# A change to a kernel

A Trainium2 kernel in raw Bass. Each change is traced through the code before it is run; then its result is given, and at the end why.

## The inputs

From the reference program:

~~~python
D_MODEL = 2048
BATCH = 1
SEQ = 256
DEPTH = 1
CTX_LEN = 256
GRID_W = 64
ATTN_HEADS = 8
ATTN_HEAD_DIM = 64
ATTN_VALUE_DIM = 2 * ATTN_HEAD_DIM
ATTN_WIDTH = ATTN_HEADS * ATTN_VALUE_DIM
QK_WIDTH = 2 * ATTN_HEADS * ATTN_HEAD_DIM
ROPE_THETA = 10000.0
Q_BLOCK = 128
POOL_WINDOWS = (2, 4, 8, 16)
POOL_GROUPS = len(POOL_WINDOWS)
POOL_WIDTH = D_MODEL // 2
POOL_GROUP_DIM = POOL_WIDTH // POOL_GROUPS
N_BRANCHES = 2
D_FF = 4 * D_MODEL
EPS = 1e-6
Q_OFF = 0
K_OFF = Q_OFF + QK_WIDTH
V_OFF = K_OFF + QK_WIDTH
P_OFF = V_OFF + ATTN_WIDTH
G_OFF = P_OFF + POOL_WIDTH
IN_WIDTH = G_OFF + N_BRANCHES * D_MODEL
DEPTH_2 = 2
N_MIXERS = 3
HEAD_DIM = 64
ROPE_DIM = HEAD_DIM // 4
ROPE_THETA_2 = 500000.0
NORM_EPS = 1e-5
A_HEADS = D_MODEL // HEAD_DIM
A_KV_HEADS = A_HEADS // 8
A_GROUP = A_HEADS // A_KV_HEADS
A_WIDTH = A_HEADS * HEAD_DIM
A_KV_WIDTH = A_KV_HEADS * HEAD_DIM
A_IN = 2 * A_WIDTH + 2 * A_KV_WIDTH
A_WINDOW = 128
A_QBLOCK = 128
B_HEADS = D_MODEL // HEAD_DIM
def setup_inputs(seed=0):
    out = dict(first_inputs(seed))
    for name, value in second_inputs(seed + 1).items():
        if name != "x":
            out[name + "_2"] = value
    return out
def setup_inputs(seed=0):
    import zlib
    import numpy as np
    out = dict(_drawn_inputs(seed))
    spreads = {}
    factors = {'q_norm_w': 4.414,
     'k_norm_w': 3.638,
     'lambda_q1': 8.0,
     'lambda_q2': 3.935,
     'norm_w_2': 8.0,
     'final_norm_w_2': 2.784,
     'a_sinks_2': 8.0,
     'b_cmp_k_pos_2': 8.0,
     'b_cmp_k_w1_2': 3.632,
     'b_cmp_k_w2_2': 3.637,
     'b_cmp_v_pos_2': 6.603}
    for name, (base, spread) in spreads.items():
        noise = np.random.default_rng([zlib.crc32(name.encode()), seed]).standard_normal(out[name].shape)
        drawn = base * np.exp(spread * noise) if base else spread * noise
        out[name] = __import__('jax').numpy.asarray(drawn.astype(out[name].dtype))
    for name, factor in factors.items():
        out[name] = (out[name] * factor).astype(out[name].dtype)
    return out
~~~

## The kernel

This version passes the check below. Parts that the changes do not touch are left out, as marked.

~~~python
from contextlib import ExitStack
import concourse.bass as bass
import concourse.mybir as mybir
import numpy as np
F32, F32R, I32 = mybir.dt.float32, mybir.dt.float32r, mybir.dt.int32
ACT = mybir.ActivationFunctionType
ALU = mybir.AluOpType
AX = mybir.AxisListType
P = 128
D = 2048
KT = D // P
NW = 512
UK = 4
L = 256
T = L // P
HEADS1, VD = 8, 128
W1 = 1024
EPS1, EPS2 = 1e-6, 1e-5
LAM_INIT = 0.8 - 0.6
HD = 64
KVG = 4
HG = 8
NC = 15
NEG = -1.0e30
# ... lines 25 to 29 left out
UNIT, GROUP = {}, {}
UNITS = _g = 0
for _name, _nu, _ng in PHASES:
    UNIT[_name], GROUP[_name] = UNITS, _g
    UNITS, _g = UNITS + _nu, _g + _ng
FRONT = [("u", 0), ("u", 1), ("k", 0), ("k", 1), ("q", 0), ("q", 1), ("v", 0), ("v", 1)]
FRONT_COLS = {"q": 0, "k": W1, "v": 2 * W1, "u": 3 * W1}
FRONT_CONDITIONS = (1, 1, 2, 2, 2, 0, 0, 0)
FRONT_PRODUCTS = [(b, rows) for b, (name, _) in enumerate(FRONT) for rows in range(2 if name in "kv" else 1)]
CONDITIONS1 = 8
COND = {"front": 0, "att": 32, "up": 64, "wo": 80}
CONDITIONS_FIRST = 8
CONDITIONS_AT = [n for _ in range(3) for n in FRONT_CONDITIONS] + 8 * [0] + 64 * [1]
LOADS = CONDITIONS_FIRST * ["mod"]
for _u in range(UNITS):
# ... lines 45 to 51 stand in the diff
for _name, _nb in BUILDS:
    BUILD[_name] = _b
    _b += _nb
RMS = {"rows": 0, "att1": 1, "mlp": 25, "a": 26, "b": 27, "final": 28}
# ... lines 56 to 64 left out
V_NORM1, V_NORM2, V_NORM_A, V_NORM_B, V_POOL, V_SUBLN, V_KPOS, V_VPOS, V_END = 0, 16, 32, 48, 64, 72, 73, 89, 105
# ... lines 66 to 70 left out
def dit_kernel(nc, a, out):
    ctx = ExitStack()
    sb = lambda n, s, d=F32: ctx.enter_context(nc.sbuf_tensor(n, s, d))
    sem = lambda n: ctx.enter_context(nc.semaphore(n))
    v3 = lambda ap, n: ap.rearrange("p (t n) -> p t n", n=n)
# ... lines 76 to 78 left out
    xhi = sb("xhi", [P, KT, L], F32R)
    xlo = sb("xlo", [P, KT, L], F32R)
# ... lines 81 to 83 left out
    with nc.sbuf_tensor("front", [P, 8192], F32), nc.sbuf_tensor("ghi", [P, KT, L], F32R) as ghi, \
# ... lines 85 to 90 left out
    res, rows, big = arena[:, 0:4096], arena[:, 4096:8192], arena[:, 8192:16384]
    res3, rows3 = v3(res, D), v3(rows, D)
    ident = sb("ident", [P, P])
    cols1 = sb("cols1", [P, P])
    cols2 = sb("cols2", [P, V_END])
# ... lines 96 to 113 left out
    rcos, rsin = v3(big[:, 2816:3200], HD), v3(big[:, 3200:3584], HD)
    posf, ang, angk, invf = (v3(big[:, 3584 + 16 * n:3600 + 16 * n], ROT) for n in range(4))
    scale_ctx, shift_ctx = big[:, 3648:3664], big[:, 3664:3680]
    junk = big[:, 4096:6144]
    qk6 = v3(qkv[:, 0:6144], W1)
    v1 = v3(qkv[:, 6144:10240], W1)
    u_rows = v3(big[:, 6144:8192], W1)
    front_out = {("q", 0): qk6[:, 0:2], ("k", 0): qk6[:, 2:4], ("k", 1): qk6[:, 4:6], ("v", 0): v1[:, 0:2], ("v", 1): v1[:, 2:4],
                 ("u", 0): u_rows}
    gates = v3(big, 2 * D)
    dT = v3(res[:, 2048:4096], L)
# ... lines 125 to 133 stand in the diff
    slab = v3(rows[:, 1024:1792], P)
    slabT = rows[:, 2304:3072]
    orow, osq = v3(rows[:, 3840:4096], VD), rows[:, 3200:3328]
    modrow2 = rows[:, 3328:3840]
    upa, upb = v3(res[:, 0:1024], NW), v3(res[:, 1024:2048], NW)
    yacc = v3(big[:, 0:4096], D)
    ga_b, gm_b = qkv[:, 4096:6144], qkv[:, 6144:8192]
    modrow3 = qkv[:, 8192:8704]
    hid = v3(rows[:, 0:2048], W1)
    q2, z2 = v3(big[:, 0:4096], D), v3(big[:, 4096:8192], D)
# ... lines 144 to 148 left out
    mean_o, rstd_o = silu_c[:, 0, 14:15], silu_c[:, 0, 15:16]
# ... lines 150 to 186 left out
    acc = ctx.enter_context(nc.psum_tensor("acc", [P, 4, NW], F32))
    turn = ctx.enter_context(nc.psum_tensor("turn", [P, 2, NW], F32))
    aux = ctx.enter_context(nc.psum_tensor("aux", [P, 2, NW], F32))
    aux_flat = aux[:, :, :].rearrange("p b n -> p (b n)")
    turn_flat = turn[:, :, :].rearrange("p b n -> p (b n)")
    raw_in = [sem(f"raw_in{i}") for i in range(4)]
    hi_ready, lo_ready = sem("hi_ready"), sem("lo_ready")
    units_used, cond_used, shared_done = sem("units_used"), sem("cond_used"), sem("shared_done")
    acc_freed = sem("acc_freed")
    turned = sem("turned")
    hi_rounded, xt_ready = sem("hi_rounded"), sem("xt_ready")
    act_chain, dve_chain = sem("act_chain"), sem("dve_chain")
    params_in, setup_turned, cols_ready = sem("params_in"), sem("setup_turned"), sem("cols_ready")
    silu_exp, modw_ready = sem("silu_exp"), sem("modw_ready")
    sumsq_ready, mean_ready, rstd_ready = sem("sumsq_ready"), sem("mean_ready"), sem("rstd_ready")
    normed, normed_act = sem("normed"), sem("normed_act")
    modcol_ready, modcol_taken = sem("modcol_ready"), sem("modcol_taken")
    modrow_ready, bias_in, c_in, rows_in = sem("modrow_ready"), sem("bias_in"), sem("c_in"), sem("rows_in")
    cond_ready, lam_done, sin_arg, sin_done = sem("cond_ready"), sem("lam_done"), sem("sin_arg"), sem("sin_done")
    lam_sum, half_set = sem("lam_sum"), sem("half_set")
    pool_in, pooled, pooled_copied = sem("pool_in"), sem("pooled"), sem("pooled_copied")
    slab_ready, slab_turned, slabT_ready = sem("slab_ready"), sem("slab_turned"), sem("slabT_ready")
# ... lines 209 to 214 stand in the diff
    weighted, final_act, final_dve = sem("weighted"), sem("final_act"), sem("final_dve")
    masks_in, roped, dup_ready, norm_set = (sem(n) for n in ("masks_in", "roped", "dup_ready", "norm_set"))
    flat_turned, flat_copied, norm_turned, norm_copied = (sem(n) for n in (
        "flat_turned", "flat_copied", "norm_turned", "norm_copied"))
    scored, topped, sink_set, exped, weighed, summed, round_summed, taken, gate_tanh, o_ready, o_hi = (sem(n) for n in (
        "scored", "topped", "sink_set", "exped", "weighed", "summed", "round_summed", "taken", "gate_tanh", "o_ready", "o_hi"))
    probs_turned = sem("probs_turned0"), sem("probs_turned1")
    probsT_ready = sem("probsT_act"), sem("probsT_dve")
    cmp_scored, cmp_topped, cmp_exped, cmp_weighed, cmp_pT_ready, v_wide_ready = (sem(n) for n in (
        "cmp_scored", "cmp_topped", "cmp_exped", "cmp_weighed", "cmp_pT_ready", "v_wide_ready"))
    cmp_w_in, blk_ready, hid_ready = (sem(n) for n in ("cmp_w_in", "blk_ready", "hid_ready"))
    gelu_x, gelu_arg, gelu_tanh, gelu_done, hT_turned, hT_ready, cmp_out, cmp_stored = (sem(n) for n in (
        "gelu_x", "gelu_arg", "gelu_tanh", "gelu_done", "hT_turned", "hT_ready", "cmp_out", "cmp_stored"))
    gated, fin_in, out_sent = sem("gated"), sem("fin_in"), sem("out_sent")
    def front_destination(p):
        b, rows = FRONT_PRODUCTS[p % 12]
        name, j = FRONT[b]
        return front_out[name, rows][:, :, j * NW:(j + 1) * NW]
    def front_done(eng, p):
        (quarter, n) = divmod(p, 12)
        b, rows = FRONT_PRODUCTS[n]
# ... lines 236 to 238 left out
        else:
            eng.wait_ge(units_used, 2 * (8 * quarter + b) + 2)
    def chained(eng, signal):
        count = [0, 0]
        def link(ins, i=None):
# ... lines 244 to 256 left out
    def _(sp):
        count = {"load": 0, "plain": 0, "mod": 0}
        def load(kind, src, narrow=False):
# ... lines 260 to 269 left out
            sp.dma_start(to, src.rearrange("(k p) n -> p k n", p=P)).then_inc(raw_in[n % 4], 16)
# ... lines 271 to 280 left out
        def load_unit(src, narrow=False):
# ... lines 282 to 297 left out
                c0 = FRONT_COLS[name] + j * NW
                load_unit(a["w_in"][quarter * 512:(quarter + 1) * 512, c0:c0 + NW])
        for h in range(HEADS1):
            for k in range(4):
# ... lines 302 to 308 stand in the diff
                load_unit(a["w_o"][k * 512:(k + 1) * 512, j * NW:(j + 1) * NW])
        for e in range(8):
            for n in range(2):
                for k in range(4):
                    load_unit(a["w_ff1"][k * 512:(k + 1) * 512, e * W1 + n * NW:e * W1 + (n + 1) * NW])
            for n in range(4):
                for k in range(2):
                    load_unit(a["w_ff2"][e * W1 + k * 512:e * W1 + (k + 1) * 512, n * NW:(n + 1) * NW])
        column_blocks(a["a_w_in"], 1, c0=D)
        column_blocks(a["a_w_in"], 4)
        column_blocks(a["a_w_in"], 4, c0=D + 2 * KVG * HD)
# ... lines 320 to 333 left out
    def _(pool):
# ... lines 335 to 352 left out
        for dst, src in small:
            slow = {"allow_slow_non_contiguous": True} if dst.dtype == I32 else {}
            pool.dma_start(dst, src, **slow).then_inc(params_in, 16)
        pool.wait_ge(half_set, 1)
        def root_of_output(n, i=None):
            pool.wait_ge(mean_ready, plus(n + 1, 3, i))
            pool.tensor_tensor(rstd_o, mean_o, neghalf[:, 0:1], ALU.pow).then_inc(rstd_ready, 1)
        def root(n, width, i=None, per=0):
# ... lines 361 to 368 stand in the diff
            root_of_output(RMS["att1"] + 2, h)
            root_of_output(RMS["att1"] + 3, h)
# ... lines 371 to 377 stand in the diff
        pool.wait_ge(acc_freed, GROUP["wo"])
        pool.dma_start(res3, a["x"].rearrange("(t p) n -> p t n", p=P)).then_inc(x_in, 16)
        root(RMS["mlp"], 2)
        pool.wait_ge(xt_ready, BUILD["hidden"])
# ... lines 382 to 410 left out
    def _(act):
# ... lines 412 to 414 left out
        def split_halves(first, n, i=None, per=0, loads=0):
            loads = loads or per
            for k, half in ((h // 2, h % 2) for h in range(first, first + n)):
                if k < UNITS:
# ... lines 419 to 421 left out
                    if k >= 2:
                        act.wait_ge(units_used, plus(2 * k - 3 + half, 2 * per, i))
                    on = slice(half * UK // 2, (half + 1) * UK // 2)
                    act.activation(whi[:, k % 2, on], raw[:, n % 4, on], ACT.Copy).then_inc(hi_ready, 1)
        def split(u, n, i=None, per=0, loads=0):
            split_halves(2 * u, 2 * n, i, per, loads)
        def group_done(last, i=None, per=0):
            act.wait_ge(units_used, plus(2 * last + 2, 2 * per, i))
        def banks(g):
            return acc[:, 2 * (g % 2):2 * (g % 2) + 2, :]
        def build(g, k, dst, scale=None, shift=None, i=None, per=0):
            bank = turn[:, g % 2, :]
            act.wait_ge(turned, plus(g + 1, per, i))
            out2 = dst[:, k:k + 2, :].rearrange("p k n -> p (k n)")
            if scale is None:
                act.activation(out2, bank, ACT.Copy).then_inc(hi_rounded, 1)
            elif shift is None:
                for n in range(2):
                    ins = act.activation(dst[:, k + n, :], bank[:, n * L:(n + 1) * L], ACT.Copy, scale=scale(k + n))
                ins.then_inc(hi_rounded, 1)
            else:
                if g % 8 >= 2:
                    act.wait_ge(xt_ready, g - 1)
                for n in range(2):
                    ins = act.activation(mtmp[:, g % 2, n * L:(n + 1) * L], bank[:, n * L:(n + 1) * L],
                                         ACT.Identity, scale=scale(k + n), bias=shift(k + n))
                link(ins)
                act.activation(out2, mtmp[:, g % 2, :], ACT.Copy).then_inc(hi_rounded, 1)
        act.dma_start(ident[:, :], a["c_ident"]).then_inc(c_in, 16)
# ... lines 451 to 454 left out
        act.activation(cols1[:, :], aux[:, 0, 0:P], ACT.Copy).then_inc(cols_ready, 1)
# ... lines 456 to 458 left out
        for i in range(4):
            if i > 0:
                act.wait_ge(sumsq_ready, i)
            act.activation(junk, arena[:, i * D:(i + 1) * D], ACT.Square, accum_out=lam[:, 4 + i:5 + i]).then_inc(sumsq_ready, 1)
        def copy_front_condition(m):
            act.wait_ge(cond_used, 4 * m + 4)
            act.wait_ge(modcol_ready, 1 + m)
            act.activation(modrow1, aux[:, 0, :], ACT.Copy).then_inc(modrow_ready, 1)
        def front_build(n):
            quarter, rows, pair = n // 4, n // 2 % 2, n % 2
            scale, shift = ((scale_x, shift_x), (scale_ctx, shift_ctx))[rows]
            dst = (xhi[:, 4 * quarter + 2 * pair:4 * quarter + 2 * pair + 2, :], chi[:, 2 * pair:2 * pair + 2, :])[rows]
            act.wait_ge(turned, n + 1)
            act.wait_ge(cond_ready, quarter + 1)
            if n >= 2:
                act.wait_ge(xt_ready, n - 1)
            if rows:
                act.wait_ge(units_used, 16 * quarter)
            for c in range(2):
                kt = 4 * quarter + 2 * pair + c
                ins = act.activation(mtmp[:, n % 2, c * L:(c + 1) * L], turn[:, n % 2, c * L:(c + 1) * L], ACT.Identity,
                                     scale=scale[:, kt:kt + 1], bias=shift[:, kt:kt + 1])
            link(ins)
            act.activation(dst.rearrange("p k n -> p (k n)"), mtmp[:, n % 2, :], ACT.Copy).then_inc(hi_rounded, 1)
        def take_product(p):
            front_done(act, p)
            act.activation(front_destination(p), banks(p), ACT.Copy).then_inc(acc_freed, 1)
        copy_front_condition(0)
        act.wait_ge(setup_turned, 2)
        act.activation(cols2[:, :], turn[:, 0, 0:V_END], ACT.Copy).then_inc(cols_ready, 1)
# ... lines 489 to 493 left out
        for quarter in range(4):
            for b in range(8):
# ... lines 496 to 515 left out
                    act.activation(ropc[:, :, :], angk, ACT.Sin).then_inc(sin_done, 1)
                if quarter == 3 and b in (3, 4):
                    for n in range(2 * (b - 3), 2 * (b - 3) + 2):
                        act.wait_ge(pooled, n + 1)
# ... lines 520 to 526 stand in the diff
                act.wait_ge(max1, plus(t + 1, T, h))
                for c in range(2):
                    ins = act.activation(prob[:, c, :], turn[:, c, :], ACT.Exp, scale=HD ** -0.5,
                                         bias=lam[:, c:c + 1], accum_out=lam[:, 2 + c:3 + c])
                ins.then_inc(exp1, 1)
            def copy_probs(t):
                act.wait_ge(attn_turned, plus(t + 1, T, h))
                act.activation(probT, aux[:, 0, :], ACT.Copy).then_inc(attnT_ready, 1)
            def copy_output(t):
                act.wait_ge(head_out, plus(t + 1, T, h))
# ... lines 537 to 559 stand in the diff
            act.activation(modrow3, aux[:, 0, :], ACT.Copy).then_inc(modrow_ready, 1)
        u0 = UNIT["up"]
        for i in range(4):
            split(u0 + 4 * i + 2, 3)
            copy_condition(i)
            split(u0 + 4 * i + 5, 1)
        for g in range(8):
            build(BUILD["mix"] + g, 2 * g, xhi, lambda k: 0.5)
        def squares(n, group, junk):
            act.wait_ge(acc_freed, group + 1)
            cols = slice(n * NW, (n + 1) * NW)
# ... lines 571 to 578 left out
        act.wait_ge(rstd_ready, RMS["mlp"] + 1)
        for n in range(4):
            cols = slice(n * NW, (n + 1) * NW)
            act.activation(rows3[:, 0, cols], res3[:, 0, cols], ACT.Copy, scale=rstd[:, 0:1]).then_inc(normed_act, 1)
        for g in range(8):
            build(BUILD["mlp"] + g, 2 * g, xhi, lambda k: scale_x[:, k:k + 1], lambda k: shift_x[:, k:k + 1])
        def quarter(e, u0, b0, last=False):
            def relu(n):
                group_done(u0 + 4 * n + 3, e, 16)
                act.activation(hid[:, :, n * NW:(n + 1) * NW], banks(n), ACT.Relu).then_inc(acc_freed, 1)
            def hidden(g):
# ... lines 590 to 618 left out
        def copy_turned(name):
            act.wait_ge(flat_turned, FLAT[name] + 1)
            act.activation(FLAT_TO[name], turn_flat, ACT.Copy).then_inc(flat_copied, 1)
        def copy_norm(n, at):
            act.wait_ge(norm_turned, n + 1)
            act.activation(at["norm"], aux[:, 1, 0:L], ACT.Copy).then_inc(norm_copied, 1)
        u0 = UNIT["a_in"]
        for g in range(5):
# ... lines 627 to 639 left out
            if g == 0:
                act.wait_ge(norm_ready, 1)
                scaled(kv_a, banks(0), ACT.Copy, norm).then_inc(acc_freed, 1)
            else:
                scaled(q2[:, :, (g - 1) * NW:g * NW], banks(g), ACT.Copy, norm_q).then_inc(acc_freed, 1)
        def attention(name):
# ... lines 646 to 663 left out
            def copy_probs(q):
# ... lines 665 to 668 left out
                act.activation(at["probT"][q % 2][:, 0:2 * keys], turn[:, 0, 0:2 * keys], ACT.Copy).then_inc(probsT_ready[0], 1)
            def gate_tanhs(g):
                act.wait_ge(acc_freed, GROUP[at["z"]] + g + 1)
                act.wait_ge(taken, r0 + 2 * g)
                act.activation(at["gate"], at["half"][g], ACT.Tanh).then_inc(gate_tanh, 1)
            def outputs(n):
                g, t = divmod(n, T)
                act.wait_ge(taken, r0 + n + 1)
                act.activation(ghi[:, 4 * g:4 * g + 4, t * P:(t + 1) * P], v3(at["o"][n], P), ACT.Copy).then_inc(o_hi, 1)
# ... lines 678 to 720 left out
        def step(kind, n):
# ... lines 722 to 730 left out
            elif kind == "turn_hidden":
# ... lines 732 to 734 left out
                else:
                    for k in range(2):
                        src = aux[:, 1, k * 60:(k + 1) * 60].rearrange("p (g n) -> p g n", g=KVG)
# ... lines 738 to 771 left out
    def _(dve):
# ... lines 773 to 786 left out
        def banks(g):
            return acc[:, 2 * (g % 2):2 * (g % 2) + 2, :]
        def build(g, k, hi, lo, scale=None, shift=False, i=None, per=0):
            dve.wait_ge(hi_rounded, plus(g + 1, per, i))
            bank = turn[:, g % 2, :]
            flat = lambda x: x[:, k:k + 2, :].rearrange("p k n -> p (k n)")
            if shift:
                dve.tensor_tensor(flat(lo), mtmp[:, g % 2, :], flat(hi).bitcast(F32), ALU.subtract).then_inc(xt_ready, 1)
            elif scale is None:
                dve.tensor_tensor(flat(lo), bank, flat(hi).bitcast(F32), ALU.subtract).then_inc(xt_ready, 1)
            else:
                for n in range(2):
                    ins = dve.scalar_tensor_tensor(lo[:, k + n, :], bank[:, n * L:(n + 1) * L], scale(k + n),
                                                   hi[:, k + n, :].bitcast(F32), ALU.mult, ALU.subtract)
                ins.then_inc(xt_ready, 1)
# ... lines 802 to 805 left out
        def mean_of_blocks(sums, eps):
            dve.wait_ge(sumsq_ready, sums)
            link(dve.tensor_reduce(mean[:, 0:T], sq_part, AX.X, ALU.add))
            dve.tensor_scalar(mean[:, 0:T], mean[:, 0:T], 1.0 / D, eps, ALU.mult, ALU.add).then_inc(mean_ready, 1)
# ... lines 810 to 812 left out
        dve.tensor_scalar(mean[:, 0:4], lam[:, 4:8], 1.0 / D, EPS1, ALU.mult, ALU.add).then_inc(mean_ready, 1)
# ... lines 814 to 818 left out
        def take_front_condition(m):
# ... lines 820 to 822 left out
            dve.tensor_copy(modcol[:, at:at + 8], aux[:, 1, 0:8]).then_inc(modcol_taken, 1)
            if shift:
                k0, k1 = 4 * quarter, 4 * quarter + 4
                dve.wait_ge(modcol_taken, 1 + m + 1)
# ... lines 827 to 833 left out
        def front_build(n):
# ... lines 835 to 838 left out
            dve.tensor_tensor(flat(lo), mtmp[:, n % 2, :], flat(hi).bitcast(F32), ALU.subtract).then_inc(xt_ready, 1)
        def add_product(p):
# ... lines 841 to 843 left out
            dve.tensor_tensor(dst, banks(p), dst, ALU.add).then_inc(acc_freed, 1)
# ... lines 845 to 873 left out
        def mean_squares(h, i):
            src = qk6[:, :, bass.ds(h * P, P)]
# ... lines 876 to 878 left out
        def prepare(h, i, root):
            src = qk6[:, :, bass.ds(h * P, P)]
# ... lines 881 to 897 left out
        for quarter in range(4):
            for b in range(8):
# ... lines 900 to 915 left out
                if quarter == 1 and b == 1:
                    dve.wait_ge(lam_done, 1)
                    link(dve.tensor_tensor(lam[:, 4:5], lam[:, 2:3], lam[:, 3:4], ALU.subtract))
                    link(dve.tensor_scalar(lam[:, 5:6], lam[:, 4:5], LAM_INIT, None, ALU.add))
                if quarter == 3 and b == 5:
                    dve.wait_ge(acc_freed, 12 * quarter + 8)
                    mean_squares(0, None)
# ... lines 923 to 928 stand in the diff
                link(dve.tensor_reduce(lam[:, 0:2], turn[:, :, :], AX.X, ALU.max), i)
                dve.tensor_scalar(lam[:, 0:2], lam[:, 0:2], -(HD ** -0.5), None, ALU.mult).then_inc(max1, 1)
                dve.wait_ge(exp1, 1 + (plus(t + 1, T, h)))
                link(dve.reciprocal(s8[:, 0, 0:2], lam[:, 2:4]), i)
                link(dve.tensor_scalar(prob[:, 1, :], prob[:, 1, :], s8[:, 0, 1:2], lam[:, 5:6], ALU.mult, ALU.mult), i)
                dve.scalar_tensor_tensor(prob[:, 0, :], prob[:, 0, :], s8[:, 0, 0:1], prob[:, 1, :], ALU.mult, ALU.subtract)\
                   .then_inc(attn1, 1)
            def output(t):
                root = RMS["att1"] + (2 if last else 3) + t
                dve.wait_ge(head_sq, 1 + (plus(t + 1, T, h)))
                link(dve.tensor_tensor_reduce(out=osq, in0=orow[:, t, :], in1=orow[:, t, :], scale=1.0, scalar=0.0, op0=ALU.mult,
# ... lines 940 to 947 stand in the diff
                    ins.then_inc(head_done, 1)
            split(u0 + 2, 1, h, 4)
            probabilities(0)
# ... lines 951 to 954 left out
            probabilities(1)
            split(u0 + 4, 1, h, 4)
            output(0)
# ... lines 958 to 963 stand in the diff
            dve.tensor_copy(modcol[:, bass.ds(h * 8, 8)], acc[:, 3, 0:8]).then_inc(modcol_taken, 1)
        with dve.Fori(0, HEADS1 - 1) as h:
            end = looped(14, HEADS1 - 1)
# ... lines 967 to 980 stand in the diff
            part = (ga_b, gm_b)[b // 4][:, (b % 4) * NW:(b % 4 + 1) * NW]
            dve.tensor_tensor(part, aux[:, 1, :], part, ALU.add).then_inc(modcol_taken, 1)
# ... lines 983 to 989 stand in the diff
                return ins
            split(u0 + 2, 2)
            gated_sum(0, upa).then_inc(acc_freed, 1)
# ... lines 993 to 1002 left out
        for n in range(4):
# ... lines 1004 to 1006 left out
            dve.wait_ge(modcol_taken, 1 + CONDITIONS1 + 12 + n)
# ... lines 1008 to 1014 left out
        dve.wait_ge(rstd_ready, RMS["mlp"] + 1)
# ... lines 1016 to 1022 left out
        def quarter(e, u0, g0, b0, s0, last=False):
# ... lines 1024 to 1027 left out
            def hidden(g):
# ... lines 1029 to 1039 left out
            for n in range(4):
# ... lines 1041 to 1050 left out
                dve.tensor_tensor(part, banks(n), part, ALU.add).then_inc(acc_freed, 1)
# ... lines 1052 to 1055 left out
        def norms(n, root):
            dve.wait_ge(sumsq_ready, 4 + 4 * T + T * n)
            dve.tensor_scalar(mean[:, 0:T], lam[:, 6:8], 1.0 / D, EPS2, ALU.mult, ALU.add).then_inc(mean_ready, 1)
# ... lines 1059 to 1082 left out
        def twice(src):
            src = src.rearrange("p t (g d) -> p t g d", g=KVG)
            dve.tensor_copy(kdup[:, :, :, 0:HD], src)
            dve.tensor_copy(kdup[:, :, :, HD:P], src).then_inc(dup_ready, 1)
# ... lines 1087 to 1101 left out
        def attention(name):
# ... lines 1103 to 1107 left out
            def half_gate(g):
                group_done(UNIT[at["z"]] + 4 * g + 3)
                dve.wait_ge(norm_copied, z0 // KVG + 1)
                dve.tensor_tensor(v3(at["half"][g], L), acc[:, 2:4, :].rearrange("p b (c n) -> p (b c) n", c=2),
                                  bc(at["norm"].unsqueeze(1), [P, 4, L]), ALU.mult).then_inc(acc_freed, 1)
# ... lines 1113 to 1115 left out
            def maxima(q):
# ... lines 1117 to 1124 left out
                for c in range(2):
                    for u in range(2):
                        k = 2 * c + u
                        h = g * HG + 4 * i + 2 * u + c
                        dve.tensor_tensor_reduce(out=prob[:, c, u, :], in0=acc[:, c, u * keys:(u + 1) * keys], in1=at["masks"][t],
                                                 scale=-1.0, scalar=sinks[:, h:h + 1] if name == "a" else -3 * NEG, op0=ALU.add,
# ... lines 1131 to 1149 left out
                dve.tensor_copy(at["probT"][q % 2][:, 512:512 + 2 * keys], turn[:, 1, 0:2 * keys]).then_inc(probsT_ready[1], 1)
# ... lines 1151 to 1294 left out
    def _(pe):
        for signal, n in ((modcol_ready, 1), (slab_turned, 1)):
            pe.sem_inc(signal, n)
        def multiply(u, k, k_units, bank0, k_first=0, hi=xhi, lo=xlo, i=None, per=0, tiles=range(UK), used=True):
            for kk in tiles:
# ... lines 1300 to 1310 left out
                if kk % 2 == 1 and used:
                    mm.then_inc(units_used, 1)
# ... lines 1313 to 1320 left out
        def condition(c, k, bank, i=None, per=0, loads=0):
# ... lines 1322 to 1332 left out
        def front_columns(m):
            pe.wait_ge(modrow_ready, m + 1)
            pe.wait_ge(modcol_taken, 1 + m)
# ... lines 1336 to 1338 left out
        def front_rows(n):
            quarter, src, pair = n // 4, (res3, rows3)[n // 2 % 2], n % 2
            if n >= 2:
                pe.wait_ge(xt_ready, n - 1)
# ... lines 1343 to 1346 left out
            mm.then_inc(turned, 1)
        def turn_rows(name, src, pairs=range(8), i=None, per=0, ready=None):
            for g in pairs:
                n = (BUILD[name] if name in BUILD else name) + g
                if ready is not None:
                    ready(g)
                if n >= 2:
                    pe.wait_ge(xt_ready, plus(n - 1, per, i))
                for k in range(2):
                    for t in range(T):
                        mm = pe.transpose(turn[:, n % 2, k * L + t * P:k * L + (t + 1) * P],
                                          src[:, t, (2 * g + k) * P:(2 * g + k + 1) * P], ident[:, :])
                mm.then_inc(turned, 1)
        def built(name, i=None, per=0):
            return lambda k: pe.wait_ge(xt_ready, plus(BUILD[name] + 2 * k + 2, per, i))
        def first_group(name, build, src, hi=xhi, lo=xlo, ready=None):
# ... lines 1363 to 1381 left out
        pe.transpose(aux[:, 0, 0:P], vec1, ident[:, :]).then_inc(setup_turned, 1)
# ... lines 1383 to 1387 left out
        pe.transpose(turn[:, 0, 0:V_END], vec2[0:V_END, :], ident[0:V_END, 0:V_END]).then_inc(setup_turned, 1)
# ... lines 1389 to 1396 left out
        for p, (quarter, (b, rows)) in enumerate((q, x) for q in range(4) for x in FRONT_PRODUCTS):
# ... lines 1398 to 1400 left out
            for part in range(2):
                pe.wait_ge(xt_ready, 4 * quarter + 2 * rows + part + 1)
# ... lines 1403 to 1408 left out
            if quarter < 3:
# ... lines 1410 to 1412 left out
                if rows == shared:
# ... lines 1414 to 1418 left out
            elif rows == shared and b in (3, 4):
                pe.wait_ge(pool_in, 16)
                pe.wait_ge(acc_freed, 12 * quarter + 2)
                for n in range(2 * (b - 3), 2 * (b - 3) + 2):
# ... lines 1423 to 1429 stand in the diff
                            mm = pe.matmul(turn[:, n % 2, c * L:(c + 1) * L], u_rows[:, t, s * P:(s + 1) * P], band[:, t, s // 2, :],
                                           start=t == 0, stop=t == T - 1)
# ... lines 1432 to 1438 stand in the diff
                multiply(u0 + k, k, 4, 0, i=h, per=4)
                condition(COND["att"] + k, k, acc[:, 2, :], h, 4, 8)
            def scores(t):
                pe.wait_ge(exp1, 1 + (plus(t, T, h)))
                for c in range(2):
                    on = slice(c * HD, (c + 1) * HD)
                    mm = pe.matmul(turn[:, c, :], slabT[on, t * P:(t + 1) * P], slabT[on, 256:768], start=True, stop=True)
                mm.then_inc(scores1, 1)
            def turn_probs(t):
                pe.wait_ge(attn1, plus(t + 1, T, h))
                for k in range(4):
                    mm = pe.transpose(aux[:, 0, k * P:(k + 1) * P], prob[:, 0, k * P:(k + 1) * P], ident[:, :])
                mm.then_inc(attn_turned, 1)
# ... lines 1452 to 1459 stand in the diff
            pe.wait_ge(head_sq, 1 + (2 * h))
            for s in range(6):
                mm = pe.transpose(aux_flat[:, s * P:(s + 1) * P], slab[:, s, :], ident[:, :])
            mm.then_inc(slab_turned, 1)
# ... lines 1464 to 1471 stand in the diff
            turn_probs(1)
            fill(3)
# ... lines 1474 to 1495 stand in the diff
            if k == 0:
                pe.wait_ge(modrow_ready, CONDITIONS1 + 8 + b)
            condition(COND["up"] + 4 * b + k, k, aux[:, 0, :])
        def spread_condition(b):
            pe.wait_ge(modrow_ready, CONDITIONS1 + 8 + b + 1)
            pe.wait_ge(modcol_taken, 1 + CONDITIONS1 + 8 + b)
            pe.matmul(aux[:, 1, :], sel[:, 0:P], modrow3, start=True, stop=True).then_inc(modcol_ready, 1)
        for i in range(4):
# ... lines 1504 to 1512 stand in the diff
        turn_rows("mix", rows3, range(4))
        for n in range(4):
            pe.wait_ge(acc_freed, g0 + n - 1)
            for k in range(4):
                if n == 0:
                    built("mix")(k)
                for kk in range(UK):
                    multiply(u0 + 4 * n + k, k, 4, 2 * ((g0 + n) % 2), tiles=(kk,))
                    if n == 0 and k == 0:
                        turn_rows("mix", rows3, (4 + kk,))
# ... lines 1523 to 1531 left out
        def quarter(e, u0, g0, b0, s0, first=False, last=False):
            def hidden(pairs):
# ... lines 1534 to 1545 left out
            pe.wait_ge(xt_ready, plus(b0 + 2, 4, e))
# ... lines 1547 to 1550 left out
            pe.wait_ge(xt_ready, plus(b0 + 4, 4, e))
            multiply(u0 + 9, 1, 2, 0, 0, hhi, hlo, e, 16)
            for n in range(1, 4):
                pe.wait_ge(acc_freed, plus(g0 + 1 + n, 6, e))
                for k in range(2):
                    multiply(u0 + 8 + 2 * n + k, k, 2, 2 * (n % 2), 0, hhi, hlo, e, 16)
                    if last and k == 0:
                        turn_rows("a", res3, (2 * n - 2, 2 * n - 1), ready=lambda g: pe.wait_ge(res_done, g // 2 + 1))
# ... lines 1559 to 1579 left out
        for g in range(5):
            pe.wait_ge(acc_freed, g0 + g - 1)
            for k in range(4):
# ... lines 1583 to 1585 left out
                if g == 0 and k == 0:
                    turn_rows("a", res3, (6, 7), ready=lambda g: pe.wait_ge(res_done, 4))
# ... lines 1588 to 1592 left out
        def multiply_gate(u, k, tiles):
            for kk in tiles:
# ... lines 1595 to 1605 left out
                if kk % 2 == 1:
                    mm.then_inc(units_used, 1)
# ... lines 1608 to 1735 left out
        through = lambda g: pe.wait_ge(acc_freed, GROUP["a_out"] + g // 2 + 1)
# ... lines 1737 to 1877 left out
~~~

## The check

Each version is built for the chip and then run in the instruction-level simulator with its race detector on. The run must end, and the outputs must be finite and agree with the reference within bounds. A version can fail by a data race, a semaphore race, a deadlock, NaN or inf, wrong values, a read of memory that it has not written, or a refusal by the build. The simulator fills memory that was never written with NaN and refuses most reads of bytes that still belong to an earlier tile.

## Change 1, to the kernel above

~~~diff
--- before.py
+++ after.py
@@ -45,7 +45,7 @@
     LOADS += ["plain"] + (CONDITIONS_AT[_u - 2] * ["mod"] if 2 <= _u < len(CONDITIONS_AT) + 2 else [])
 LOAD_OF_UNIT = [n for n, kind in enumerate(LOADS) if kind == "plain"]
 LOAD_OF_COND = [n for n, kind in enumerate(LOADS) if kind == "mod"]
-BUILDS = [("front", 16), ("heads", 4), ("pool", 4), ("mix", 8), ("mlp", 8), ("hidden", 32),
+BUILDS = [("front", 16), ("mix", 8), ("mlp", 8), ("hidden", 32),
           ("a", 8), ("b", 8)]
 BUILD = {}
 _b = 0
@@ -125,9 +125,9 @@
     cflat = sb("cflat", [P, 2 * KT + 30])
     cvec = cflat[:, 0:2 * KT].rearrange("p (k c) -> p k c", c=2)
     band = rows[:, 2048:4096].rearrange("p (s g n) -> p s g n", s=2, g=4)
-    poolw = rows[:, 2048:4096].rearrange("p (g c n) -> p g c n", g=4, c=2)
+    poolw = big[:, 6144:8192].rearrange("p (g c n) -> p g c n", g=4, c=2)
     cosw, sinw = v3(tab[:, 0:384], HD), v3(tab[:, 384:768], HD)
-    heads = v3(res[:, 0:2048], W1)
+    heads = v3(res[:, 0:2048], L)
     prob = v3(rows[:, 0:1024], NW)
     probT = rows[:, 1792:2304]
     slab2 = v3(rows[:, 0:768], P)
@@ -209,6 +209,8 @@
     scores1, max1, exp1, attn1 = sem("scores1"), sem("max1"), sem("exp1"), sem("attn1")
     attn_turned, attnT_ready, head_out, head_done = sem("attn_turned"), sem("attnT_ready"), sem("head_out"), sem("head_done")
     head_sq = sem("head_sq")
+    y_done, y_ready, head_turned, headT_ready, up_hi, up_ready = (sem(n) for n in (
+        "y_done", "y_ready", "head_turned", "headT_ready", "up_hi", "up_ready"))
     x_in, squared, res_done, norm_ready = (sem(n) for n in ("x_in", "squared", "res_done", "norm_ready"))
     zeroed, q_roped, sinks_set = sem("zeroed"), sem("q_roped"), sem("sinks_set")
     gT_ready, gates_turned = sem("gT_ready"), sem("gates_turned")
@@ -302,7 +304,7 @@
                 load_unit(a["w_in"][k * 512:(k + 1) * 512, 2 * D + h * NW:2 * D + (h + 1) * NW])
         for j in range(4):
             for k in range(4):
-                up = (a["w_a_up"], a["w_b_up"])[k // 2]
+                up = (a["w_b_up"], a["w_a_up"])[k // 2]
                 load_unit(up[(k % 2) * 512:(k % 2 + 1) * 512, j * NW:(j + 1) * NW])
         for j in range(4):
             for k in range(4):
@@ -361,8 +363,10 @@
             pool.wait_ge(mean_ready, plus(n + 1, per, i))
             pool.tensor_tensor(rstd[:, 0:width], mean[:, 0:width], neghalf[:, 0:width], ALU.pow).then_inc(rstd_ready, 1)
         root(RMS["rows"], 4)
-        pool.wait_ge(turned, BUILD["heads"])
+        pool.wait_ge(turned, BUILD["mix"])
         pool.dma_start(band, a["c_band"]).then_inc(pool_in, 16)
+        pool.wait_ge(pooled, 4)
+        pool.dma_start(poolw, a["pool_w"].rearrange("g (c p) n -> p g c n", p=P)).then_inc(pool_in, 16)
         root(RMS["att1"], 12)
         with pool.Fori(0, HEADS1 - 1) as h:
             root(RMS["att1"] + 1, 12, h, 3)
@@ -371,7 +375,6 @@
         root_of_output(RMS["att1"] + 22)
         root_of_output(RMS["att1"] + 23)
         pool.wait_ge(modcol_taken, 1 + CONDITIONS1 + 8)
-        pool.dma_start(poolw, a["pool_w"].rearrange("g (c p) n -> p g c n", p=P)).then_inc(pool_in, 16)
         pool.dma_start(ga_b, a["b_mod"][2 * D:3 * D].partition_broadcast(P)).then_inc(bias_in, 16)
         pool.dma_start(gm_b, a["b_mod"][5 * D:6 * D].partition_broadcast(P)).then_inc(bias_in, 16)
         pool.dma_start(tab[:, 0:672], a["c_masks"]).then_inc(masks_in, 16)
@@ -520,7 +523,24 @@
                         act.activation(dT[:, 2 * n:2 * n + 2, :].rearrange("p k n -> p (k n)"), turn[:, n % 2, :], ACT.Copy)\
                            .then_inc(pooled_copied, 1)
         u0, g0 = UNIT["att"], GROUP["att"]
-        with act.Fori(0, HEADS1) as h:
+        def copy_pool(g):
+            act.wait_ge(y_done, g + 1)
+            for d in range(2):
+                ins = act.activation(dT[:, 2 * g + d, :], acc[:, 3, d * L:(d + 1) * L], ACT.Copy,
+                                     scale=cols2[:, V_POOL + 2 * g + d:V_POOL + 2 * g + d + 1])
+            ins.then_inc(y_ready, 1)
+        def copy_head(h):
+            act.wait_ge(head_turned, h + 1)
+            act.activation(heads[:, h, :], aux[:, 1, 256:512], ACT.Copy, scale=cols2[:, V_SUBLN:V_SUBLN + 1]).then_inc(headT_ready, 1)
+        def round_up(g):
+            src = dT[:, 2 * g:2 * g + 2, :] if g < 4 else heads[:, 2 * g - 8:2 * g - 6, :]
+            act.wait_ge(units_used, 2 * (UNIT["up"] - 4 + 2 * (g // 4) + 1) + 2)
+            if g < 4:
+                act.wait_ge(y_ready, g + 1)
+            else:
+                act.wait_ge(headT_ready, 2 * g - 6)
+            act.activation(xhi[:, 2 * g:2 * g + 2, :], src, ACT.Copy).then_inc(up_hi, 1)
+        for h in range(HEADS1):
             act.wait_ge(slab_turned, 1 + (h + 1))
             act.activation(slabT, aux_flat[:, 0:768], ACT.Copy).then_inc(slabT_ready, 1)
             def exponentials(t):
@@ -537,23 +557,30 @@
                 act.activation(orow[:, t, :], aux[:, 1, 0:VD], ACT.Copy).then_inc(head_sq, 1)
             split(u0 + 2, 1, h, 4, 8)
             exponentials(0)
+            if h < 4:
+                copy_pool(h)
             split(u0 + 3, 1, h, 4, 8)
             copy_probs(0)
+            if h:
+                copy_head(h - 1)
             exponentials(1)
             split(u0 + 4, 1, h, 4, 8)
             copy_output(0)
             copy_probs(1)
+            if h == HEADS1 - 1:
+                for g in range(4):
+                    round_up(g)
             group_done(u0 + 3, h, 4)
-            act.activation(gates[:, :, bass.ds(h * NW, NW)], banks(0), ACT.Tanh, scale=0.5).then_inc(acc_freed, 1)
+            act.activation(gates[:, :, h * NW:(h + 1) * NW], banks(0), ACT.Tanh, scale=0.5).then_inc(acc_freed, 1)
             act.wait_ge(modcol_ready, 1 + plus(CONDITIONS1, 1, h))
             act.wait_ge(cond_used, plus(COND["att"] + 4, 4, h))
             act.activation(modrow2, acc[:, 2, :], ACT.Copy).then_inc(modrow_ready, 1)
+            copy_output(1)
             split(u0 + 5, 1, h, 4, 8)
-            copy_output(1)
-        for g in range(4):
-            build(BUILD["heads"] + g, 2 * g, xhi, lambda k: cols2[:, V_SUBLN:V_SUBLN + 1])
-        for g in range(4):
-            build(BUILD["pool"] + g, 8 + 2 * g, xhi, lambda k: cols2[:, V_POOL + k - 8:V_POOL + k - 7])
+        for g in range(4, 7):
+            round_up(g)
+        copy_head(7)
+        round_up(7)
         def copy_condition(b):
             act.wait_ge(cond_used, COND["up"] + 4 * b + 4)
             act.wait_ge(modcol_ready, 1 + CONDITIONS1 + 8 + b)
@@ -923,6 +950,10 @@
                 if quarter == 3 and b == 6:
                     prepare(0, None, RMS["att1"] + 1)
         u0 = UNIT["att"]
+        def low_up(g):
+            dve.wait_ge(up_hi, g + 1)
+            src = dT[:, 2 * g:2 * g + 2, :] if g < 4 else heads[:, 2 * g - 8:2 * g - 6, :]
+            dve.tensor_tensor(xlo[:, 2 * g:2 * g + 2, :], src, xhi[:, 2 * g:2 * g + 2, :].bitcast(F32), ALU.subtract).then_inc(up_ready, 1)
         def head(h, i, last=False):
             def probabilities(t):
                 dve.wait_ge(scores1, plus(t + 1, T, h))
@@ -940,8 +971,7 @@
                                               op1=ALU.add, accum_out=mean_o), i)
                 dve.tensor_scalar(mean_o, mean_o, 1.0 / VD, EPS1, ALU.mult, ALU.add).then_inc(mean_ready, 1)
                 dve.wait_ge(rstd_ready, plus(root, 3, h))
-                ins = dve.tensor_scalar(heads[:, t, bass.ds(h * VD, VD)], orow[:, t, :], rstd_o, 1.0 - LAM_INIT,
-                                        ALU.mult, ALU.mult)
+                ins = dve.tensor_scalar(orow[:, t, :], orow[:, t, :], rstd_o, 1.0 - LAM_INIT, ALU.mult, ALU.mult)
                 if t == 0:
                     link(ins, i)
                 else:
@@ -958,6 +988,9 @@
             dve.wait_ge(attn_turned, plus(2, T, h))
             if not last:
                 prepare(h + 1, i, plus(RMS["att1"] + 2, 3, h))
+            else:
+                for g in range(4):
+                    low_up(g)
             split(u0 + 5, 1, h, 4)
             output(1)
             dve.wait_ge(modcol_ready, 1 + plus(CONDITIONS1 + 1, 1, h))
@@ -967,14 +1000,13 @@
             head(h, h)
             end()
         head(HEADS1 - 1, None, last=True)
-        for g in range(4):
-            build(BUILD["heads"] + g, 2 * g, xhi, xlo, lambda k: cols2[:, V_SUBLN:V_SUBLN + 1])
-        for g in range(4):
-            build(BUILD["pool"] + g, 8 + 2 * g, xhi, xlo, lambda k: cols2[:, V_POOL + k - 8:V_POOL + k - 7])
+        for g in range(4, 7):
+            low_up(g)
         dve.wait_ge(modcol_taken, 1 + CONDITIONS1 + 8)
         link(dve.tensor_tensor(scale_x[:, :], mc[:, 0, 16:32], cols1[:, 64:80], ALU.add))
         link(dve.scalar_tensor_tensor(scale_x[:, :], scale_x[:, :], 1.0, cols2[:, V_NORM2:V_NORM2 + KT], ALU.add, ALU.mult))
         dve.tensor_tensor(shift_x[:, :], mc[:, 0, 0:16], cols1[:, 48:64], ALU.add).then_inc(cond_ready, 1)
+        low_up(7)
         dve.wait_ge(bias_in, 32)
         def add_condition(b):
             dve.wait_ge(modcol_ready, 1 + CONDITIONS1 + 8 + b + 1)
@@ -983,7 +1015,7 @@
         for i in range(4):
             u0 = UNIT["up"] + 4 * i
             cols = slice(i * NW, (i + 1) * NW)
-            ga = (slice(i * NW, (i + 1) * NW), slice(D + i * NW, D + (i + 1) * NW))
+            ga = (slice(D + i * NW, D + (i + 1) * NW), slice(i * NW, (i + 1) * NW))
             def gated_sum(n, dst):
                 for t in range(T):
                     ins = dve.scalar_tensor_tensor(dst[:, t, :], gates[:, t, ga[n]], 1.0, acc[:, 2 * n + t, :], ALU.add, ALU.mult)
@@ -1423,7 +1455,7 @@
                     if n >= 2:
                         pe.wait_ge(pooled_copied, n - 1)
                     else:
-                        pe.wait_ge(xt_ready, BUILD["heads"])
+                        pe.wait_ge(xt_ready, BUILD["mix"])
                     for c in range(2):
                         s = 2 * n + c
                         for t in range(T):
@@ -1432,7 +1464,23 @@
                     mm.then_inc(pooled, 1)
         pe.wait_ge(pooled_copied, 4)
         u0, g0 = UNIT["att"], GROUP["att"]
-        with pe.Fori(0, HEADS1) as h:
+        def turn_head(h):
+            pe.wait_ge(head_done, h + 1)
+            if h:
+                pe.wait_ge(headT_ready, h)
+            for t in range(T):
+                mm = pe.transpose(aux[:, 1, 256 + t * P:256 + (t + 1) * P], orow[:, t, :], ident[:, :])
+            mm.then_inc(head_turned, 1)
+        def pool_product(g):
+            if g == 0:
+                pe.wait_ge(pool_in, 32)
+            pe.wait_ge(modcol_taken, 1 + CONDITIONS1 + g)
+            for d in range(2):
+                for c in range(2):
+                    mm = pe.matmul(acc[:, 3, d * L:(d + 1) * L], poolw[:, g, c, d * P:(d + 1) * P], dT[:, 2 * g + c, :],
+                                   start=c == 0, stop=c == 1)
+            mm.then_inc(y_done, 1)
+        for h in range(HEADS1):
             def fill(k):
                 if k == 0:
                     pe.wait_ge(acc_freed, plus(g0, 1, h))
@@ -1452,8 +1500,10 @@
             def output(t):
                 pe.wait_ge(attnT_ready, plus(t + 1, T, h))
                 pe.wait_ge(head_sq, 1 + plus(t, T, h))
+                if h and t == 0:
+                    pe.wait_ge(headT_ready, h)
                 for k in range(4):
-                    mm = pe.matmul(aux[:, 1, 0:VD], probT[:, k * P:(k + 1) * P], v1[:, k, bass.ds(h * VD, VD)],
+                    mm = pe.matmul(aux[:, 1, 0:VD], probT[:, k * P:(k + 1) * P], v1[:, k, h * VD:(h + 1) * VD],
                                    start=k == 0, stop=k == 3)
                 mm.then_inc(head_out, 1)
             pe.wait_ge(slab_ready, h + 1)
@@ -1464,8 +1514,12 @@
             fill(0)
             pe.wait_ge(slabT_ready, h + 1)
             scores(0)
+            if h < 4:
+                pool_product(h)
             fill(1)
             turn_probs(0)
+            if h:
+                turn_head(h - 1)
             scores(1)
             fill(2)
             output(0)
@@ -1474,22 +1528,12 @@
             output(1)
             pe.wait_ge(modrow_ready, plus(CONDITIONS1 + 1, 1, h))
             pe.wait_ge(modcol_taken, 1 + plus(CONDITIONS1, 1, h))
+            if h < 4:
+                pe.wait_ge(y_ready, h + 1)
             for s in range(4):
                 mm = pe.matmul(acc[:, 3, 2 * s:2 * s + 2], modrow2[:, s * P:(s + 1) * P], sel[:, P:P + 2],
                                start=True, stop=True)
             mm.then_inc(modcol_ready, 1)
-        pe.wait_ge(head_done, HEADS1)
-        turn_rows("heads", heads, range(4))
-        pe.wait_ge(pool_in, 32)
-        for g in range(4):
-            n = BUILD["pool"] + g
-            pe.wait_ge(xt_ready, n - 1)
-            for d in range(2):
-                for c in range(2):
-                    mm = pe.matmul(turn[:, n % 2, d * L:(d + 1) * L], poolw[:, g, c, d * P:(d + 1) * P],
-                                   dT[:, 2 * g + c, :], start=c == 0, stop=c == 1)
-            mm.then_inc(turned, 1)
-        pe.wait_ge(xt_ready, BUILD["mix"])
         pe.wait_ge(acc_freed, GROUP["up"])
         u0, g0 = UNIT["up"], GROUP["up"]
         def condition_of_sum(b, k):
@@ -1504,9 +1548,13 @@
             for k in range(4):
                 if k % 2 == 0:
                     pe.wait_ge(acc_freed, g0 + 2 * i + k // 2 - 1)
+                if i == 0:
+                    pe.wait_ge(up_ready, 2 * k + 2)
                 multiply(u0 + 4 * i + k, k % 2, 2, 2 * (k // 2), 8 * (k // 2))
                 if i > 0 and k == 0:
                     spread_condition(i - 1)
+                if i == 0 and k == 0:
+                    turn_head(HEADS1 - 1)
                 condition_of_sum(i, k)
         pe.wait_ge(acc_freed, GROUP["wo"])
         u0, g0 = UNIT["wo"], GROUP["wo"]
~~~

### Trace

1. Hunks in order.
- BUILDS drops "heads" and "pool"; BUILD["mix"] falls from 24 to 16.
- `poolw` moves to big[6144:8192]; `heads` becomes 8 tiles of 256 columns in res[0:2048].
- Six semaphores are added.
- SP loads w_b_up for k=0,1 and w_a_up for k=2,3.
- The pool queue loads `poolw` after `pooled` 4.
- ACT gains copy_pool, copy_head and round_up, its loop is unrolled, and copy_output(1) moves before split(u0+5).
- DVE gains low_up, scales `orow` in place, and swaps `ga`.
- PE gains turn_head (aux bank 1, 256:512) and pool_product (acc bank 3). It loses the block after the loop, and the up phase waits on `up_ready`.

2. Counts. "front" has 16 builds, so `pool.wait_ge(turned, BUILD["mix"])` and `pe.wait_ge(xt_ready, BUILD["mix"])` still mean 16. Eight increments of `turned`, `hi_rounded` and `xt_ready` vanish together on PE, ACT and DVE. The shift of 8 keeps bank parity and `g % 8`. Mix build 16 waits xt_ready 15, which is long met, so what frees turn bank 0? The last readers are head 7's maxima and exponentials(1). PE passed `attnT_ready` 16 for output(1), and that increment follows exponentials(1) on ACT, which itself waited max1. The bank is free.

3. Where does poolw land? big[6144:8192] is also `u_rows` and, through `gates = v3(big, 2 * D)`, gates[:,1,2048:4096]. The u_rows readers are the pooled matmuls; `pool.wait_ge(pooled, 4)` precedes the DMA. Tanh of h=0..3 writes big[0:2048] and big[4096:6144]; h=4 writes 6144:6656. By then ACT has passed y_done 4 in copy_pool(3) at h=3, so all poolw reads are complete. PE waits `pool_in` 32 before the first read, and the second DMA starts only after the 16 was consumed.

4. Does the new pool-queue wait block a root? Pooled comes from PE at quarter 3, b=3,4. It needs the band, acc_freed, xt_ready and pooled_copied. The first att1 root serves mean_squares(0) at b=5. PE needs nothing from that root before pooled 4, so there is no cycle.

5. acc bank 3. At h=0, fill(0) first waits `acc_freed` g0, so the front's banks are all freed. pool_product(g) waits modcol_taken 9+g: 9 at g=0, and 12 at g=3, which is the take of head 2. Each (d) group closes before the next starts, so clearing the bank's written bits harms no open sum; the condition sum lives in bank 2. ACT reads bank 3 after y_done g+1, and PE waits `y_ready` h+1 before its four modcol matmuls. copy_pool overwrites only dT[2g], dT[2g+1], already consumed.

6. aux bank 1. The Trainium skill's PSUM page makes two engines on one bank and quadrant a collision even at disjoint columns, so each pair counts.
- h=1: slab transposes write columns 0:256 of the bank; ACT copies them; PE passes slabT_ready 2 before scores(0).
- turn_head(0) waits head_done 1, then writes 256:512. ACT copy_probs(0) reads bank 0 meanwhile, a different bank.
- copy_head(0) reads bank 1. The next PE write there is output(0), after `pe.wait_ge(headT_ready, h)` = 1.
- output(1) waits head_sq for copy_output(0), and the next slab transposes wait head_sq 1+2h.
- Head 7: turn_head(7) waits head_done 8 and headT_ready 7. PE then writes only bank 0 until spread_condition(0) at i=1. Before that it needs up_ready 8, which stands on up_hi 8 and headT_ready 8. No collision remains.

7. orow in place. DVE writes it and signals head_done at t=1, with t=0 linked before. Could ACT overwrite it for head h+1 while PE still transposes? copy_output(0) waits head_out from output(0), which PE issues after turn_head(h). The PSUM page says matmuls start and complete in program order, so the transposes are done. DVE's write for head h precedes attn1 of h+1, on which head_out depends. The link count per DVE iteration is unchanged, so `looped(14, ...)` still fits.

8. xhi and xlo overwritten early. UNIT["up"]-4 is head 7's k=0. For g<4 the wait is 2*(up-3)+2, so k=0 and k=1, tiles 0..7, are finished; round_up(0..3) writes exactly tiles 0..7. For g≥4 it is 2*up, all finished. low_up waits up_hi, so xlo inherits the order. headT_ready is 2, 4, 6, 8 for g=4..7, matching heads 0-1, 2-3, 4-5, 6-7.

9. PE reads: i=0 waits up_ready 2, 4, 6, 8. `multiply` uses tiles 0-3, 4-7, 8-11, 12-15; g pairs (0,1) to (6,7) match. Later i need nothing new.

10. Removed wait on xt_ready. It also covered head 7's modcol read of acc bank 3 and the modrow2 read of bank 2. Group 0 uses banks 0,1, freed by the last tanh through acc_freed. Banks 2,3 are first written at k=2 after up_ready 6; low_up(5) stands after head 7's modcol copy on DVE, a strict FIFO queue. modrow_ready was waited inside h=7. Covered.

11. Can the tail deadlock? ACT copy_head(7) waits on PE's turn_head(7), which follows unit up. That unit was split by both engines within head 7 (`u0 + 4`), and up_ready 2 comes from DVE inside head 7. low_up(0..3) needs ACT after copy_probs(1), which needs only attn_turned and fill(2). PE's k=1 uses unit up+1, split on ACT before round_up(4) and on DVE before output(1). The k=2 unit is split after round_up(7), reached once turn_head(7) has run. ACT's moved copy_output(1) waits output(1), which PE issues before asking for modrow_ready. No cycle.

12. Values. Group 0 is now pooling with w_b_up, xhi tiles 0..7 and gates D+i*NW, the block from heads 4..7. Group 1 is attention with w_a_up and gates i*NW. The scale columns are V_POOL+2g+d and V_SUBLN, as before. Head h transposed is feature tile h. The combination of upa and upb is partly left out; both branches get the same gated form in the printed lines.

13. gated_sum(0, upa) writes res[0:1024], holding heads 0..3; DVE passed up_hi 8 in low_up(7) first. orow lies in rows3[:,1,1792:2048], touched only at i=3. gm_b's DMA waits modcol_taken 17, after head 7 is done with v1.

14. Legality. The transposes are fp32 [128,128] into PSUM, ACT reads PSUM with a [P,1] scale, and low_up's two SBUF inputs both start at partition 0. `plus` and `split` get Python integers; the body of `plus` is left out, but the same calls already take constants.

15. No fault was found. The riskiest access is turn_head sharing aux bank 1 with output and copy_head; `pe.wait_ge(headT_ready, h)` closes it. Next is the early poolw load over the gates, closed by y_done 4 on ACT. The remaining doubt lies in omitted lines. The forecast is a pass.

Verdict before the run: it passes the check (chance of passing: 85 in 100).

### Result

The version passed the check. It also gave the right result on a Trainium2 chip.

## Why change 1 passed

A near version failed with a data race:

~~~text
PsumBankConflict: PSUM bank conflict (core 0): PE WRITE(aux) and the earlier Activation READ(aux) both use PSUM bank 7, partitions 0-31, and nothing orders them: the earlier instruction is Activation instruction #186 and engine PE is only synchronized with Activation instructions through #185.
Prior Instruction I-1490 : ACT Activation wait:S[head_turned]>=1 out=[dt.float32@arena_set:[[16384, 128], [1, 256]]] in=[dt.float32@aux_set+768:[[1024, 128], [1, 256]], 0, dt.float32@cols2_set+72:[[105, 128], [1, 1]], 0] func=ActivationFunctionType.Copy  update:S[headT_ready]++1
[cut]
~~~

From that version to this one:

~~~diff
--- before.py
+++ after.py
@@ -1501,4 +1501,6 @@
                 pe.wait_ge(attnT_ready, plus(t + 1, T, h))
                 pe.wait_ge(head_sq, 1 + plus(t, T, h))
+                if h and t == 0:
+                    pe.wait_ge(headT_ready, h)
                 for k in range(4):
                     mm = pe.matmul(aux[:, 1, 0:VD], probT[:, k * P:(k + 1) * P], v1[:, k, h * VD:(h + 1) * VD],
~~~

The tightest place is `aux` bank 1 in the iteration of head h. `turn_head(h - 1)` writes its columns 256:512 and ACT's `copy_head(h - 1)` reads them. PE's `output(0)` then writes columns 0:128 of the same bank. The columns are disjoint, but the Trainium skill's PSUM page says TensorE and ScalarE on one bank and quadrant collide even so.

The two older waits of `output(0)` do not cover that read. At h=1 `attnT_ready` must reach 3, which `copy_probs(0)` raises just before `copy_head(0)` on ACT. `head_sq` must reach 3, and head 0's output copies already raise it there. Only `if h and t == 0: pe.wait_ge(headT_ready, h)` orders the write after the read.

The near version lacks just those two lines. Its message names an ACT read that waits `head_turned`>=1, reads `aux_set+768` (bank 1, column 256) and increments `headT_ready`, which is `copy_head(0)`. PE is synchronized only through #185, one before #186, which fits `copy_probs(0)`. The PE instruction is not named; it is likely the first matmul of `output(0)` at h=1.

Elsewhere the bank is guarded by `slabT_ready`, `head_sq` and `head_done`, and after head 7 by `up_ready` 8.

The trace in hindsight. The forecast was right, and step 6 decided it: it found the shared bank and closed it with the `headT_ready` wait whose absence makes the near version fail.

Step 11 is false in one clause: `copy_probs(1)` "needs only attn_turned and fill(2)". ACT first runs `copy_output(0)`, which at head 7 waits `head_out` 15; `round_up` then also waits `units_used` and `y_ready`. PE issues `output(0)` before all of the tail, so there is still no cycle.

Recounted and holding: `modcol_taken` 9 to 12, `up_ready` 2 to 8, and the `poolw` alias with the gates of heads 4 to 7.

Step 12 on the sum of the two branches, step 13 on "touched only at i=3" and step 14 on `plus` rest partly on left-out lines; the pass in the simulator and the right result on the chip settle those doubts.

To carry over. When a change puts a new transpose and its ScalarE copy into a PSUM bank that other matmuls use at other columns, check that the next TensorE write to that bank and quadrant waits for that copy, by its own semaphore or by one that is raised only after the copy has completed, as `up_ready` 8 is after head 7. A wait on the ScalarE instruction just before the copy does not cover it.
